# A change to a kernel

A Trainium2 kernel in Tile for eight cores. Each change is traced through the code before it is run; then its result is given, and at the end why.

## The inputs

From the reference program:

~~~python
D_MODEL = 1024
BATCH = 1
SEQ = 2048
DEPTH = 1
HEAD_DIM = 64
A_Q_HEADS = 8
A_KV_HEADS = 2
A_WINDOW = 128
B_GROUPS = ((128, 1), (512, 4), (2048, 16))
B_HEADS_PER_GROUP = 8
A_WIDTH = A_Q_HEADS * HEAD_DIM
B_WIDTH = B_HEADS_PER_GROUP * HEAD_DIM
N_BRANCHES = 2
N_BUCKETS = 32
MAX_DISTANCE = 1024
REL_HEADS = A_Q_HEADS + len(B_GROUPS) * B_HEADS_PER_GROUP
PROJ_SIZES = (A_WIDTH, A_KV_HEADS * HEAD_DIM, A_KV_HEADS * HEAD_DIM,
              len(B_GROUPS) * B_WIDTH, len(B_GROUPS) * B_WIDTH, len(B_GROUPS) * B_WIDTH,
              A_WIDTH, B_WIDTH, N_BRANCHES * D_MODEL)
IN_WIDTH = sum(PROJ_SIZES)
EPS = 1e-6
NEG_INF = -1e30
kernel_name = "hybrid_gated_window_dilated_attention_block"
_drawn_inputs = setup_float32
def setup_float32(seed: int = 0) -> dict:
    key = jax.random.key(0)
    ks = jax.random.split(key, 16)
    f32 = jnp.float32
    x = jax.random.normal(ks[0], (BATCH, SEQ, D_MODEL), f32)
    norm_gain = 1.0 + 0.02 * jax.random.normal(ks[1], (DEPTH, D_MODEL), f32)
    w_in = jax.random.normal(ks[2], (DEPTH, D_MODEL, IN_WIDTH), f32) * D_MODEL ** -0.5
    q_norm_a = 1.0 + 0.02 * jax.random.normal(ks[3], (DEPTH, HEAD_DIM), f32)
    k_norm_a = 1.0 + 0.02 * jax.random.normal(ks[4], (DEPTH, HEAD_DIM), f32)
    q_norm_b = 1.0 + 0.02 * jax.random.normal(ks[5], (DEPTH, HEAD_DIM), f32)
    k_norm_b = 1.0 + 0.02 * jax.random.normal(ks[6], (DEPTH, HEAD_DIM), f32)
    sink_a = 0.5 * jax.random.normal(ks[7], (DEPTH, A_Q_HEADS), f32)
    rel_bias = 0.5 * jax.random.normal(ks[8], (N_BUCKETS, REL_HEADS), f32)
    w_branch_a = jax.random.normal(ks[9], (DEPTH, A_WIDTH, D_MODEL), f32) * A_WIDTH ** -0.5
    w_branch_b = jax.random.normal(ks[10], (DEPTH, B_WIDTH, D_MODEL), f32) * B_WIDTH ** -0.5
    b_merge = 0.1 * jax.random.normal(ks[11], (DEPTH, N_BRANCHES, D_MODEL), f32)
    w_out = jax.random.normal(ks[12], (DEPTH, D_MODEL, D_MODEL), f32) * D_MODEL ** -0.5
    return {"x": x, "norm_gain": norm_gain, "w_in": w_in, "q_norm_a": q_norm_a,
            "k_norm_a": k_norm_a, "q_norm_b": q_norm_b, "k_norm_b": k_norm_b,
            "sink_a": sink_a, "rel_bias": rel_bias, "w_branch_a": w_branch_a,
            "w_branch_b": w_branch_b, "b_merge": b_merge, "w_out": w_out}
def setup_float32(seed=0):
    import zlib
    import numpy as np
    out = dict(_drawn_inputs(seed))
    spreads = {}
    factors = {'norm_gain': 8.0,
     'q_norm_a': 8.0,
     'k_norm_a': 8.0,
     'q_norm_b': 8.0,
     'k_norm_b': 8.0,
     'sink_a': 8.0,
     'rel_bias': 3.027,
     'b_merge': 8.0}
    for name, (base, spread) in spreads.items():
        noise = np.random.default_rng([zlib.crc32(name.encode()), seed]).standard_normal(out[name].shape)
        drawn = base * np.exp(spread * noise) if base else spread * noise
        out[name] = jnp.asarray(drawn.astype(out[name].dtype))
    for name, factor in factors.items():
        out[name] = (out[name] * factor).astype(out[name].dtype)
    return out
def setup_inputs():
    return {k: jnp.asarray(v).astype(jnp.bfloat16) for k, v in setup_float32(0).items()}
~~~

## The kernel

This version passes the check below.

~~~python
import math
import ml_dtypes
import numpy as np
import concourse.bass as bass
from concourse import mybir
from concourse.dve_ops import TENSOR_TENSOR_REDUCE, TENSOR_TENSOR_REDUCE_ADD_MIN
from concourse.libnrt import PhysicalAddress, get_dma_mask_from_physical
from concourse.masks import make_identity
from concourse.replica_groups import logical_to_physical_core_id
F32 = mybir.dt.float32
BF = mybir.dt.bfloat16
FH = mybir.dt.float16
AF = mybir.ActivationFunctionType
OP = mybir.AluOpType
AX = mybir.AxisListType
PSUM = bass.MemoryType.PSUM
DRAM = bass.MemoryType.DRAM
S = 2048
D = 1024
NT = 16
KD = 8
EPS = 1e-6
NEG = -1e30
ALL = [list(range(8))]
DIL = (1, 1, 4, 16)
HALF = (128, 64, 64, 64)
def input_shard_spec():
    return {"sink_a": (None, ("core_a", "core_b", "hbm"))}
def _bucket(rel):
    half = 16
    me = 8
    n = np.abs(rel)
    nf = np.maximum(n, me).astype(np.float32)
    large = me + (
        np.log(nf / np.float32(me)).astype(np.float32)
        / np.float32(math.log(1024 / me))
        * np.float32(half - me)
    ).astype(np.int32)
    large = np.minimum(large, half - 1)
    return (rel > 0).astype(np.int32) * half + np.where(n < me, n, large)
def _onehots():
    oh = np.zeros((33, 4, 512), np.float32)
    j = np.arange(512)
    rel = j - 255
    for g in range(4):
        ok = np.abs(rel) <= HALF[g]
        b = _bucket(rel * DIL[g])
        oh[b[ok], g, j[ok]] = 1.0
        oh[32, g, j[~ok]] = 1.0
    return oh.astype(ml_dtypes.bfloat16)
def kernel(tc, ins, outs):
    nc = tc.nc
    x = ins["x"]
    out = outs[0]
    w_in = ins["w_in"]
    pid = nc.partition_id()
    PE = nc.tensor
    oh_dram = nc.inline_tensor(_onehots(), name="bucket_onehot")
    from contextlib import ExitStack
    with ExitStack() as st:
        cst = st.enter_context(tc.tile_pool(name="cst", bufs=1))
        dram = st.enter_context(tc.tile_pool(name="dram", bufs=1, space=DRAM))
        wk = st.enter_context(tc.tile_pool(name="wk", bufs=2))
        pp = st.enter_context(tc.tile_pool(name="pp", bufs=2, space=PSUM))
        xn = cst.tile([128, 2, D], BF, name="xn", tag="wmg")
        po = nc.sync.snap(pid + 0)
        pa = nc.scalar.snap(pid + 0)
        for j, h, c in ((0, 0, 0), (0, 1, 3), (1, 0, 1), (1, 1, 2)):
            eng, o = (nc.scalar, pa) if h else (nc.sync, po)
            eng.dma_start(
                xn[64 * h : 64 * h + 64, j, :],
                x[0, c * 512 : (c + 1) * 512, :].rearrange("(s i) d -> i s d", i=64)[:, bass.ds(o, 1), :].rearrange(
                    "i s d -> i (s d)"))
        rows = cst.tile([32, 128], BF, name="rows")
        nc.vector.memset(rows[:], 0.0)
        nc.sync.dma_start(rows[0:8, :], ins["norm_gain"][0, :].rearrange("(k p) -> k p", p=128))
        wraw = cst.tile([128, KD, 896], BF, name="wraw", tag="w16a")
        kv = (pid >> 2) * 64
        hd = pid * 64
        def load_w(eng, slot, base, o, n):
            o = eng.snap(o)
            for g in range(n):
                eng.dma_start(
                    wraw[:, :, (slot + g) * 64 : (slot + g + 1) * 64],
                    w_in[0, :, base + 512 * g : base + 512 * g + 512][:, bass.ds(o, 64)].rearrange(
                        "(k p) c -> p k c", p=128),
                )
        load_w(nc.scalar, 0, 0, hd, 1)
        load_w(nc.scalar, 1, 768, hd, 3)
        load_w(nc.scalar, 4, 512, kv, 1)
        load_w(nc.scalar, 5, 2304, hd, 3)
        load_w(nc.scalar, 8, 640, kv, 1)
        load_w(nc.scalar, 9, 3840, hd, 3)
        load_w(nc.scalar, 12, 5376, hd, 2)
        rbh = cst.tile([33, 4], BF, name="rbh")
        nc.vector.memset(rbh[:], NEG)
        nc.sync.dma_start(
            rbh[0:32, :], ins["rel_bias"][:, :].rearrange("b (g h) -> b g h", h=8)[:, :, bass.ds(po, 1)].rearrange(
                "b g h -> b (g h)"))
        oh = cst.tile([33, 4, 512], BF, name="oh", tag="yT")
        nc.sync.dma_start(oh[:], oh_dram[:, :, :])
        hTo = cst.tile([128, 4, 64, KD], FH, name="hTo", tag="hTo")
        hT = cst.tile([128, 4, 8, 64 * KD], FH, name="hT", tag="big")
        xst = ExitStack()
        cc = xst.enter_context(tc.collective(replica_groups=ALL, shared_outs=[hT[:]], sems=4))
        order = ExitStack()
        order.enter_context(tc.manual_schedule(engines={mybir.EngineType.Pool}))
        idf = cst.tile([128, 128], F32, name="idf")
        make_identity(nc, idf[:])
        idb = cst.tile([128, 128], BF, name="idb")
        nc.vector.tensor_copy(idb[:], idf[:])
        idh = cst.tile([128, 128], FH, name="idh")
        eye = nc.vector.tensor_copy(idh[:], idf[:])
        mhalf = cst.tile([128, 8], F32, name="mhalf")
        nc.gpsimd.memset(mhalf[:], -0.5)
        zer = cst.tile([128, 512], BF, name="zer")
        nc.vector.memset(zer[:], 0.0)
        qz = [cst.tile([128, S], FH, name=f"qz{g}") for g in range(4)]
        for g in range(4):
            lo = 64 if g in (0, 2) else 0
            (nc.vector if g < 2 else nc.gpsimd).memset(qz[g][lo : lo + 64, :], 0.0)
        warm = cst.tile([128, 1], F32, name="warm")
        nc.scalar.activation(warm[:], idf[:, 0:1], AF.Tanh)
        def warm_up(n):
            for i in range(n):
                wps = pp.tile([128, 512], F32, name="wps", tag="pq")
                PE.matmul(wps[:], idb[:], zer[:], start=True, stop=True)
        warm_up(6)
        gain = cst.tile([128, KD], F32, name="gain")
        so = cst.tile([128, 2], F32, name="so")
        ro = cst.tile([128, 2], F32, name="ro")
        xop = []
        def put_rows(c):
            j, h = ((0, 0), (1, 0), (1, 1), (0, 1))[c]
            return nc.vector.tensor_tensor(
                hTo[:, c, :, :].rearrange("p i k -> p k i"), xop[j][:, :, 64 * h : 64 * h + 64],
                gain[:].unsqueeze(2).to_broadcast([128, KD, 64]), op=OP.mult)
        for j in range(2):
            junk = wk.tile([128, D], BF, name="junk", tag="ptS")
            with tc.issue_after(eye.ins):
                nc.vector.custom_op(
                    TENSOR_TENSOR_REDUCE, out=junk[:], in0=xn[:, j, :], in1=xn[:, j, :],
                    s0=EPS, s1=1.0 / D, accum_out=so[:, j : j + 1])
            nc.gpsimd.tensor_tensor(ro[:, j : j + 1], so[:, j : j + 1], mhalf[:, 0:1], op=OP.pow)
            xh = wk.tile([128, D], FH, name="xh", tag="ptS")
            nc.vector.tensor_scalar_mul(xh[:], xn[:, j, :], ro[:, j : j + 1])
            ps = pp.tile([128, KD, 128], FH, name="xop", tag="tr")
            if j == 0:
                gps = pp.tile([128, 32], BF, name="gps", tag="acc", bufs=1)
                PE.transpose(gps[:], rows[:], idb[0:32, 0:32])
                nc.vector.tensor_copy(gain[:], gps[:, 0:8])
            for k in range(KD):
                lastp = PE.transpose(ps[:, k, :], xh[:, k * 128 : (k + 1) * 128], idh[:])
            xop.append(ps)
            if j == 0:
                put_rows(0)
        for c in range(1, 4):
            last = put_rows(c)
        def send_rows(c):
            inc = cc.remote_dma_broadcast_einops(
                hT[:, c], hTo[:, c].rearrange("p i k -> p (i k)"), remote_sem=cc.sems[c], repeat="R p f -> S p R f")
            cc.wait_inc(cc.sems[c], inc, acquire=[hT[:, c]])
        send_rows(0)
        send_rows(1)
        late = ExitStack()
        late.enter_context(tc.issue_after(last.ins))
        late.enter_context(tc.issue_after(lastp.ins))
        hTv = hT[:].rearrange("p c r (i k) -> p (c r i) k", k=KD)
        rows2 = cst.tile([32, 128], BF, name="rows2")
        nc.vector.memset(rows2[:], 0.0)
        nc.sync.dma_start(rows2[8:24, :], ins["b_merge"][0].rearrange("g d -> (g d)").rearrange("(k p) -> k p", p=128))
        for col, nm in enumerate(("q_norm_a", "q_norm_b", "k_norm_a", "k_norm_b")):
            nc.sync.dma_start(
                rows2[24 + col : 25 + col, :].rearrange("p (h c) -> p h c", h=2),
                ins[nm][0:1, :].unsqueeze(1).to_broadcast([1, 2, 64]))
        sink_b = cst.tile([128, 1], BF, name="sink_b")
        nc.vector.memset(sink_b[:], 0.0)
        nc.sync.dma_start(sink_b[:], ins["sink_a"][0:1, 0:1].to_broadcast([128, 1]))
        cols = cst.tile([128, 32], F32, name="cols")
        bm = cst.tile([128, 16], F32, name="bm")
        hg = cst.tile([128, 2], F32, name="hg")
        sink = cst.tile([128, 1], F32, name="sink")
        def columns():
            bps = pp.tile([128, 32], BF, name="bps", tag="acc", bufs=1)
            PE.transpose(bps[:], rows2[:], idb[0:32, 0:32])
            nc.vector.tensor_copy(cols[:], bps[:])
            nc.vector.tensor_scalar_mul(bm[:], cols[:, 8:24], 0.5)
            nc.vector.scalar_tensor_tensor(hg[:], cols[:, 24:26], 0.125, cols[:, 26:28], op0=OP.mult, op1=OP.mult)
            nc.vector.tensor_copy(sink[:], sink_b[:])
        kT = cst.tile([128, 2, S], FH, name="kT", tag="kT")
        va = cst.tile([128, NT, 66], BF, name="va")
        vs1 = cst.tile([128, 17, 66], BF, name="vs1")
        vs4 = cst.tile([128, 4, 5, 66], BF, name="vs4")
        vs16 = cst.tile([128, 16, 66], BF, name="vs16")
        nc.gpsimd.memset(va[:, :, 64:65], 1.0)
        nc.gpsimd.memset(vs1[:, :, 64:65], 1.0)
        nc.gpsimd.memset(vs4[:, :, :, 64:65], 1.0)
        nc.gpsimd.memset(vs16[:, :, 64:65], 1.0)
        vd = dram.tile([2, S, 64], BF, name="vd")
        sgT = cst.tile([128, 2, 8, 128], BF, name="sgT")
        nd = [cst.tile([128, NT, 66], F32, name=f"nd{g}") for g in range(3)]
        comb = cst.tile([128, 2, NT, 66], F32, name="comb")
        nd.append(comb[:, 1])
        ndd = dram.tile([2, S, 66], F32, name="ndd")
        bias = [None] * 4
        def make_bias(g):
            bsk = dram.tile([128 * 512 + 512], BF, name=f"bsk{g}")
            lhs = wk.tile([33, 128], BF, name="rbrep")
            nc.vector.tensor_copy(lhs[:], rbh[:, g : g + 1].to_broadcast([33, 128]))
            pl = pp.tile([128, 512], F32, name="pl", tag="sc")
            PE.matmul(pl[:], lhs[:], oh[:, g, :], start=True, stop=True)
            lrep = wk.tile([128, 512], BF, name="lrep", tag="sb", bufs=4)
            nc.vector.tensor_copy(lrep[:], pl[:])
            nc.sync.dma_start(bsk[0 : 128 * 512].rearrange("(p j) -> p j", p=128), lrep[:])
            n = 384 if g == 0 else 256
            bt = cst.tile([128, n], BF, name=f"bias{g}")
            c0 = 255 - (128 if g == 0 else 64)
            src = bsk[c0 : c0 + 128 * 511].rearrange("(p j) -> p j", j=511)[:, 0:n]
            nc.sync.dma_start(bt[:], src)
            bias[g] = bt
        for g in range(4):
            make_bias(g)
        warm_up(6)
        late.close()
        qns = {}
        sgs = {}
        def proj_phases(t):
            pq = pp.tile([128, 512], F32, name="pq", tag="pq")
            for k in range(KD):
                lh = hTv[:, t * 128 : (t + 1) * 128, k]
                mm = PE.matmul(pq[:], lh, wraw[:, k, 0:512], start=(k == 0), stop=(k == KD - 1))
            sq = wk.tile([128, 512], F32, name="sq")
            nc.scalar.activation(sq[:], pq[:], AF.Square)
            s8 = wk.tile([128, 8], F32, name="s8")
            nc.vector.tensor_reduce(s8[:], sq[:].rearrange("p (h c) -> p h c", c=64), axis=AX.X, op=OP.add)
            nc.gpsimd.tensor_scalar(s8[:], s8[:], 1.0 / 64, EPS, op0=OP.mult, op1=OP.add)
            r8 = wk.tile([128, 8], F32, name="r8")
            nc.gpsimd.tensor_tensor(r8[:], s8[:], mhalf[:, 0:8], op=OP.pow)
            yield mm
            pv = pp.tile([128, 384], F32, name="pv", tag="pv", bufs=1)
            for k in range(KD):
                lh = hTv[:, t * 128 : (t + 1) * 128, k]
                PE.matmul(pv[:], lh, wraw[:, k, 512:896], start=(k == 0), stop=(k == KD - 1))
            vz = wk.tile([128, 6, 64], BF, name="vz", bufs=3)
            nc.scalar.activation(vz[:], pv[:].rearrange("p (h c) -> p h c", c=64), AF.Copy)
            th = wk.tile([128, 2, 64], F32, name="th")
            nc.scalar.activation(th[:], pv[:, 256:384].rearrange("p (h c) -> p h c", c=64), AF.Tanh, scale=0.5)
            qn = wk.tile([128, 512], FH, name="qn", bufs=4)
            nc.vector.tensor_tensor(
                qn[:].rearrange("p (h c) -> p h c", c=64), pq[:].rearrange("p (h c) -> p h c", c=64),
                r8[:].unsqueeze(2).to_broadcast([128, 8, 64]), op=OP.mult)
            qns[t] = qn
            sg = wk.tile([128, 2, 64], BF, name="sg", bufs=4)
            nc.vector.scalar_tensor_tensor(sg[:], th[:], 1.0, vz[:, 4:6, :], op0=OP.add, op1=OP.mult)
            sgs[t] = sg
            nc.gpsimd.tensor_copy(va[:, t, 0:64], vz[:, 0, :])
            nc.gpsimd.tensor_copy(vs1[(64 if t else 0) : (128 if t else 64), t, 0:64], vz[0:64, 1, :])
            nc.gpsimd.tensor_copy(vs1[0:64, t + 1, 0:64], vz[64:128, 1, :])
            nc.sync.dma_start(
                vd[:, t * 128 : (t + 1) * 128, :].rearrange("g p d -> p g d"), vz[:, 2:4, :])
            if t % 4 == 1:
                c = t // 4
                if c == 0:
                    nc.sync.dma_start(vs4[0:64, :, 0, 0:64], vd[0, 0:256, :].rearrange("(p r) d -> p r d", r=4))
                else:
                    s4 = 512 * c - 256
                    nc.sync.dma_start(
                        vs4[:, :, c, 0:64], vd[0, s4 : s4 + 512, :].rearrange("(p r) d -> p r d", r=4))
            if t == NT - 1:
                nc.sync.dma_start(vs4[0:64, :, 4, 0:64], vd[0, S - 256 : S, :].rearrange("(p r) d -> p r d", r=4))
                nc.sync.dma_start(vs16[:, :, 0:64], vd[1, :, :].rearrange("(p r) d -> p r d", r=16))
            yield
        def qk_pair(i):
            cs = slice(i * 256, (i + 1) * 256)
            ps = pp.tile([128, 4, 256], FH, name="qkp", tag="tr")
            for b in range(4):
                for j in range(2):
                    PE.transpose(ps[:, b, j * 128 : (j + 1) * 128], qns[2 * i + j][:, b * 128 : (b + 1) * 128], idh[:])
            nc.vector.tensor_copy(kT[:, :, cs], ps[:, 2:4, :])
            nc.scalar.activation(qz[0][0:64, cs], ps[0:64, 0, :], AF.Copy, scale=hg[0:64, 0:1])
            nc.vector.tensor_scalar_mul(qz[1][64:128, cs], ps[64:128, 0, :], hg[64:128, 1:2])
            nc.scalar.activation(qz[2][0:64, cs], ps[0:64, 1, :], AF.Copy, scale=hg[0:64, 1:2])
            nc.vector.tensor_scalar_mul(qz[3][64:128, cs], ps[64:128, 1, :], hg[64:128, 1:2])
            pst = pp.tile([128, 256], BF, name="sgp", tag="tr")
            for j in range(2):
                PE.transpose(pst[:, j * 128 : (j + 1) * 128], sgs[2 * i + j][:].rearrange("p h c -> p (h c)"), idb[:])
            nc.vector.tensor_scalar_mul(
                sgT[:, :, i], pst[:].rearrange("p (n j) -> p j n", j=2), 0.5)
        def a_tile(t):
            k0 = max(0, t - 1)
            k1 = min(NT, t + 2)
            blocks = [((kb - k0) * 128, 128, va[:, kb, 0:65]) for kb in range(k0, k1)]
            return (0, t, qz[0][:, t * 128 : (t + 1) * 128], kT[:, 0, k0 * 128 : k1 * 128],
                    (k1 - k0) * 128, (k0 - t + 1) * 128, blocks)
        def win_tile(g, col, q_ap, k_fn, ln, j, vblk):
            lo = max(0, 128 * j - 64)
            hi = min(ln, 128 * j + 192)
            o = 64 if j == 0 else 128
            blocks = [(0, o, vblk(j, o)), (o, hi - lo - o, vblk(j + 1, hi - lo - o))]
            return (g, col, q_ap, k_fn(lo, hi), hi - lo, lo - (128 * j - 64), blocks)
        def g1_tile(t):
            return win_tile(1, t, qz[1][:, t * 128 : (t + 1) * 128], lambda lo, hi: kT[:, 0, lo:hi], S, t,
                            lambda b, rows: vs1[0:rows, b, 0:65])
        def g4_tile(m):
            j, r = divmod(m, 4)
            k4 = kT[:, 1, :].rearrange("p (n r) -> p r n", r=4)
            q4 = qz[2][:].rearrange("p (n r) -> p r n", r=4)
            return win_tile(2, m, q4[:, r, 128 * j : 128 * (j + 1)], lambda lo, hi: k4[:, r, lo:hi], 512, j,
                            lambda b, rows: vs4[0:rows, r, b, 0:65])
        def g16_tile(r):
            k16 = kT[:, 1, :].rearrange("p (n r) -> p r n", r=16)
            q16 = qz[3][:].rearrange("p (n r) -> p r n", r=16)
            return (3, r, q16[:, r, :], k16[:, r, :], 128, 64, [(0, 128, vs16[:, r, 0:65])])
        def attend(tiles):
            for phase in attend_phases(tiles):
                pass
        def attend_phases(tiles):
            n = len(tiles)
            bank = None
            probs = []
            scores = []
            for g, col, q_ap, k_ap, nk, b0, blocks in tiles:
                if bank is None or used + nk > 512:
                    bank = pp.tile([128, 512], F32, name="sps", tag="sc")
                    used = 0
                PE.matmul(bank[:, used : used + nk], q_ap, k_ap, start=True, stop=True)
                scores.append(bank[:, used : used + nk])
                used += nk
            for (g, col, q_ap, k_ap, nk, b0, blocks), ps in zip(tiles, scores):
                sb = wk.tile([128, 384], F32, name="sb", bufs=4)
                nm = nd[g][:, col, 65:66]
                nc.vector.custom_op(
                    TENSOR_TENSOR_REDUCE_ADD_MIN,
                    out=sb[:, 0:nk], in0=ps, in1=bias[g][:, b0 : b0 + nk],
                    s0=3.0e38, s1=-1.0, accum_out=nm)
                p = wk.tile([128, 384], FH, name="pr", bufs=4)
                nc.scalar.activation(p[:, 0:nk], sb[:, 0:nk], AF.Exp, bias=nm, scale=-1.0)
                probs.append(p)
            yield
            pt = pp.tile([128, 8, 128], FH, name="ptp", tag="tr")
            nb = 0
            where = []
            for (g, col, q_ap, k_ap, nk, b0, blocks), p in zip(tiles, probs):
                for o, rows, v_ap in blocks:
                    PE.transpose(pt[0:rows, nb, :], p[:, o : o + rows], idh[:])
                    where.append((nb, rows))
                    nb += 1
            ptS = wk.tile([128, 8, 128], FH, name="ptS", bufs=2)
            if all(rows == 128 for _, rows in where):
                nc.vector.tensor_copy(ptS[:, 0:nb, :], pt[:, 0:nb, :])
            else:
                for b, rows in where:
                    nc.vector.tensor_copy(ptS[0:rows, b, :], pt[0:rows, b, :])
            yield
            acc = pp.tile([128, 4, 65], F32, name="acc", tag="acc", bufs=1)
            nb = 0
            for i, (g, col, q_ap, k_ap, nk, b0, blocks) in enumerate(tiles):
                for bi, (o, rows, v_ap) in enumerate(blocks):
                    PE.matmul(acc[:, i, :], ptS[0:rows, nb, :], v_ap,
                              start=(bi == 0), stop=(bi == len(blocks) - 1))
                    nb += 1
            gs = [t[0] for t in tiles]
            if all(g == gs[0] for g in gs):
                c0 = tiles[0][1]
                dc = tiles[1][1] - c0
                nc.scalar.copy(nd[gs[0]][:, c0 : c0 + dc * (n - 1) + 1 : dc, 0:65], acc[:, 0:n, :])
            else:
                for i, t in enumerate(tiles):
                    nc.scalar.copy(nd[t[0]][:, t[1], 0:65], acc[:, i, :])
            yield
        def store_nd(g, c):
            if g == 1:
                d = ndd[0, c * 512 : (c + 1) * 512, :].rearrange("(t p) d -> p t d", p=128)
            else:
                d = ndd[1, c * 512 : (c + 1) * 512, :].rearrange("(p r) d -> p r d", r=4)
            nc.sync.dma_start(d, nd[g][:, 4 * c : 4 * c + 4, :])
        wmg = cst.tile([128, 2, KD, D], BF, name="wmg", tag="wmg")
        def after_x(dst):
            nc.gpsimd.tensor_copy(dst, hT[:, 3, 7, 511:512])
        def load_wmg(b):
            for i in range(2):
                after_x(wmg[:, b, 0, i * 512 : i * 512 + 1])
                nc.sync.dma_start(
                    wmg[:, b, :, i * 512 : (i + 1) * 512],
                    w_in[0, :, 6400 + b * D + i * 512 : 6400 + b * D + i * 512 + 512].rearrange(
                        "(k p) c -> p k c", p=128))
        xo = cst.tile([128, 2, D], BF, name="xo")
        hTg = cst.tile([128, 256 * KD], FH, name="hTg", tag="hTo")
        hTov = hTg[:].rearrange("p (n j k) -> p j n k", n=128, j=2)
        def load_xo():
            after_x(xo[:, 0, 0:1])
            after_x(xo[:, 1, 0:1])
            o = nc.sync.snap(pid * 256)
            xs = x[0, bass.ds(o, 256), :].rearrange("(n j) d -> j n d", j=2)
            for j in range(2):
                nc.sync.dma_start(xo[:, j, :], xs[j])
            o = nc.sync.snap(pid * 2048)
            nc.sync.dma_start(
                hTg[:], hT[:].rearrange("p c r f -> p (c r f)")[:, bass.ds(o, 2048)])
        gT = cst.tile([128, 16, 256], FH, name="gT")
        def gate_block(i):
            ps = pp.tile([128, 256], F32, name="mgp", tag="pq")
            for k in range(KD):
                PE.matmul(ps[:].rearrange("p (j n) -> p j n", j=2), wmg[:, i // 8, k, (i % 8) * 128 : (i % 8 + 1) * 128], hTov[:, :, :, k],
                          start=(k == 0), stop=(k == KD - 1))
            nc.scalar.activation(gT[:, i, :], ps[:], AF.Tanh, bias=bm[:, i : i + 1], scale=0.5)
        proj = [proj_phases(t) for t in range(NT)]
        for s in range(NT + 4):
            tiles = []
            i = s - 4
            if 0 <= i < NT:
                tiles += [a_tile(i), g1_tile(i)]
            m = s - 8
            if 0 <= m < NT:
                tiles.append(g4_tile(m))
            att = attend_phases(tiles) if tiles else iter(())
            next(att, None)
            if s < NT:
                mm = next(proj[s])
                if s == 1:
                    with tc.issue_after(mm.ins):
                        columns()
            if s % 2 == 0 and 2 <= s <= NT:
                qk_pair(s // 2 - 1)
            next(att, None)
            if s < NT:
                next(proj[s])
            next(att, None)
            if s in (1, 3):
                send_rows((s + 3) // 2)
            if s == 3:
                xst.close()
            if s == 5:
                load_wmg(0)
            if s == 6:
                load_xo()
            if s == 8:
                load_wmg(1)
            if 0 <= i < NT and i % 4 == 3:
                store_nd(1, i // 4)
            if 0 <= m < NT and m % 4 == 3:
                store_nd(2, m // 4)
        order.close()
        wlate = cst.tile([128, 2 * 4 * D + KD * D], BF, name="wlate", tag="big")
        wbr = wlate[:, 0 : 8 * D].rearrange("p (b h d) -> p b h d", b=2, h=4)
        wo = wlate[:, 8 * D :].rearrange("p (k d) -> p k d", k=KD)
        def load_wbr(b, after):
            v = ins["w_branch_b" if b else "w_branch_a"][0].rearrange("(u s p) d -> u p s d", u=2, p=64)
            nc.vector.tensor_copy(wbr[:, b, 0, 0:1], after)
            nc.sync.dma_start(wbr[0:64, b], v[b])
            nc.sync.dma_start(wbr[64:128, b], v[1 - b])
        attend([g4_tile(m) for m in range(12, 16)])
        store_nd(2, 3)
        load_wbr(0, vs16[:, 15, 63:64])
        yT = cst.tile([128, 2, 8, 128], BF, name="yT", tag="yT")
        yRA = cst.tile([128, 2, 8, 128], BF, name="yRA")
        yRB = cst.tile([128, 2, 8, 128], BF, name="yRB")
        yst = ExitStack()
        cy = yst.enter_context(
            tc.collective(replica_groups=ALL, shared_outs=[yRA[:], yRB[:]], sems=4, stream="y"))
        def exchange(b, j):
            hs = slice(64 * b, 64 * b + 64)
            dst = (yRB if b else yRA)[hs, j]
            inc = cy.remote_dma_broadcast_einops(
                dst, yT[hs, j], remote_sem=cy.sems[2 * b + j], rearrange="R p S f -> S p R f")
            cy.wait_inc(cy.sems[2 * b + j], inc, acquire=[dst])
        l16 = [cst.tile([128, 16, 66], F32, name=f"l16{g}", tag=f"nd{g + 1}") for g in range(2)]
        for g in range(2):
            nc.sync.dma_start(l16[g][:], ndd[g, :, :].rearrange("(p r) d -> p r d", r=16))
        load_wbr(1, l16[1][:, 15, 63:64])
        nc.vector.tensor_copy(wo[:, 0, 0:1], l16[1][:, 15, 63:64])
        nc.sync.dma_start(wo, ins["w_out"][0].rearrange("(k p) c -> p k c", p=128))
        n1, n4 = l16
        B65 = [128, 16, 65]
        m14 = comb[:, 0, :, 65]
        nc.vector.tensor_tensor(m14, n1[:, :, 65], n4[:, :, 65], op=OP.min)
        e2 = cst.tile([128, 2, 16], F32, name="e2")
        nc.vector.tensor_tensor(e2[:, 0], m14, n1[:, :, 65], op=OP.subtract)
        nc.vector.tensor_tensor(e2[:, 1], m14, n4[:, :, 65], op=OP.subtract)
        nc.scalar.activation(e2[:], e2[:], AF.Exp)
        nc.vector.tensor_tensor(n1[:, :, 0:65], n1[:, :, 0:65], e2[:, 0].unsqueeze(2).to_broadcast(B65), op=OP.mult)
        nc.gpsimd.tensor_tensor(n4[:, :, 0:65], n4[:, :, 0:65], e2[:, 1].unsqueeze(2).to_broadcast(B65), op=OP.mult)
        nc.vector.tensor_tensor(comb[:, 0, :, 0:65], n1[:, :, 0:65], n4[:, :, 0:65], op=OP.add)
        oBC = cst.tile([128, 4, 2, 4, 64], BF, name="oBC", tag="qz1")
        def merge(g):
            j, h = g // 2, g % 2
            o = slice(8 * h + j, 8 * h + j + 7, 2)
            mx, den = comb[:, :, o, 65], comb[:, :, o, 64]
            mm = wk.tile([128, 4], F32, name="mm")
            nc.vector.tensor_tensor(mm[:], mx[:, 0], mx[:, 1], op=OP.min)
            f2 = wk.tile([128, 2, 4], F32, name="f2")
            nc.vector.tensor_tensor(f2[:], mm[:].unsqueeze(1).to_broadcast([128, 2, 4]), mx, op=OP.subtract)
            nc.scalar.activation(f2[:], f2[:], AF.Exp)
            dd = wk.tile([128, 2, 4], F32, name="dd")
            nc.vector.tensor_tensor(dd[:], f2[:], den, op=OP.mult)
            ds = wk.tile([128, 4], F32, name="ds")
            nc.vector.tensor_tensor(ds[:], dd[:, 0], dd[:, 1], op=OP.add)
            nc.vector.reciprocal(ds[:], ds[:])
            nc.vector.tensor_tensor(f2[:], f2[:], ds[:].unsqueeze(1).to_broadcast([128, 2, 4]), op=OP.mult)
            nc.vector.tensor_tensor(
                oBC[:, g], comb[:, :, o, 0:64], f2[:].unsqueeze(3).to_broadcast([128, 2, 4, 64]), op=OP.mult)
            yp = pp.tile([128, 4, 128], F32, name="ypb", tag="sc")
            for r in range(4):
                for b in range(2):
                    PE.matmul(yp[64:128, r, :], oBC[:, g, b, r, :], idb[:],
                              start=(r == 0 and b == 0), stop=(b == 1), skip_group_check=True)
            r8 = slice(4 * h, 4 * h + 4)
            nc.vector.tensor_tensor(
                yT[64:128, j].rearrange("p s (q r) -> p (s q) r", r=8)[:, :, r8],
                yp[64:128].rearrange("p r q -> p q r"),
                sgT[64:128, j].rearrange("p s (u r) -> p (s u) r", r=8)[:, :, r8], op=OP.mult)
            if g % 2 == 1:
                exchange(1, j)
        for g in range(4):
            attend([g16_tile(8 * (g % 2) + 2 * r + g // 2) for r in range(4)])
            if g:
                merge(g - 1)
        merge(3)
        esk = cst.tile([128, NT], F32, name="esk")
        nc.scalar.activation(esk[:], nd[0][:, :, 65], AF.Exp, bias=sink[:], scale=1.0)
        nc.vector.tensor_tensor(esk[:], esk[:], nd[0][:, :, 64], op=OP.add)
        ca = cst.tile([128, NT], F32, name="ca")
        nc.vector.reciprocal(ca[:], esk[:])
        oa = cst.tile([128, NT, 64], BF, name="oa", tag="qz0")
        nc.gpsimd.tensor_tensor(oa[:], nd[0][:, :, 0:64], ca[:].unsqueeze(2).to_broadcast([128, NT, 64]), op=OP.mult)
        for c in range(4):
            yp = pp.tile([128, 512], F32, name="ypa", tag="pv", bufs=1)
            for j in range(4):
                PE.matmul(yp[0:64, j * 128 : (j + 1) * 128], oa[:, 4 * c + j, :], idb[:],
                          start=(j == 0), stop=True, skip_group_check=True)
            yv = yp[0:64, :].rearrange("p (n j) -> p j n", j=2)
            for j in range(2):
                nc.vector.tensor_tensor(
                    yT[0:64, j, 2 * c : 2 * c + 2].rearrange("p s n -> p (s n)"), yv[:, j],
                    sgT[0:64, j, 2 * c : 2 * c + 2].rearrange("p s n -> p (s n)"), op=OP.mult)
        for j in range(2):
            exchange(0, j)
            nc.scalar.copy(yRA[64:128, j, 0:4, :], yRA[0:64, j, 4:8, :])
        yst.close()
        for i in range(16):
            gate_block(i)
        taA = cst.tile([128, KD, 256], F32, name="taA")
        for i in range(0, KD, 2):
            pa = pp.tile([128, 2, 256], F32, name="pa", tag="tr")
            for u in range(2):
                for h in range(4):
                    PE.matmul(pa[:, u, :].rearrange("p (j n) -> p j n", j=2), wbr[:, 0, h, (i + u) * 128 : (i + u + 1) * 128], yRA[:, :, h, :],
                              start=(h == 0), stop=(h == 3))
            nc.vector.scalar_tensor_tensor(taA[:, i : i + 2], gT[:, i : i + 2, :], 1.0, pa[:], op0=OP.add, op1=OP.mult)
        mT = cst.tile([128, KD, 256], BF, name="mT", tag="kT")
        ob = cst.tile([128, 2, D], BF, name="ob", tag="qz3")
        full = cst.tile([128, 4, 7, 512], BF, name="full", tag="wmg")
        Pool, SP = mybir.EngineType.Pool, mybir.EngineType.SP
        with tc.collective(replica_groups=ALL, shared_outs=[full[:]], sems=4, stream="out") as cc:
            cc.wait_entry_barrier(synchronizes=[full[:]])
            for j in range(2):
                js = slice(j * 128, (j + 1) * 128)
                nc.vector.tensor_copy(yRB[0:64, j, 0:4, :], yRB[64:128, j, 4:8, :])
                for q in range(2):
                    pb = pp.tile([128, 4, 128], F32, name="pb", tag="tr")
                    for u in range(4):
                        i = 4 * q + u
                        for h in range(4):
                            PE.matmul(pb[:, u, :], wbr[:, 1, h, i * 128 : (i + 1) * 128], yRB[:, j, h, :],
                                      start=(u == 0 and h == 0), stop=(h == 3), skip_group_check=True)
                    tb = wk.tile([128, 4, 128], F32, name="tb", tag="sq")
                    nc.vector.scalar_tensor_tensor(
                        tb[:], gT[:, 8 + 4 * q : 12 + 4 * q, js], 1.0, pb[:], op0=OP.add, op1=OP.mult)
                    nc.vector.tensor_tensor(mT[:, 4 * q : 4 * q + 4, js], tb[:], taA[:, 4 * q : 4 * q + 4, js], op=OP.add)
                for hf in range(2):
                    cs = slice(hf * 512, (hf + 1) * 512)
                    ps = pp.tile([128, 512], F32, name="op", tag="sc")
                    for k in range(KD):
                        PE.matmul(ps[:], mT[:, k, js], wo[:, k, cs], start=(k == 0), stop=(k == KD - 1))
                    nc.vector.scalar_tensor_tensor(ob[:, j, cs], ps[:], 0.5, xo[:, j, cs], op0=OP.mult, op1=OP.add)
                    n = 2 * j + hf
                    for arm in tc.SwitchCoreId([Pool, SP], n=128):
                        r = arm.logical % 8
                        first = arm.logical - r
                        phys = [logical_to_physical_core_id(first + q, arm.node_id_4) for q in range(8)]
                        masks = [get_dma_mask_from_physical(p, phys[0]) for p in phys]
                        if r:
                            to = PhysicalAddress.from_phys(phys[0])
                            cc.remote_dma(full[:, n, r - 1, :], ob[:, j, cs], remote_sem=cc.sems[n],
                                          pid=to.pnc, routing_id=to.rid, dma_engine_mask=masks[r])
                        else:
                            inc = sum(bin(m).count("1") for m in masks[1:])
                            cc.wait_inc(cc.sems[n], inc, acquire=[full[:, n]])
                            ov = out[0, :, cs].rearrange("(s n j) d -> j n s d", s=8, j=2)[j]
                            nc.sync.dma_start(ov[:, 0, :], ob[:, j, cs])
                            nc.sync.dma_start(ov[:, 1:4, :], full[:, n, 0:3])
                            nc.sync.dma_start(ov[:, 4:8, :], full[:, n, 3:7])
~~~

## The check

Each version is built for the chip and then run in the instruction-level simulator with its race detector on. The run must end, and the outputs must be finite and agree with the reference within bounds. A version can fail by a data race, a semaphore race, a deadlock, NaN or inf, wrong values, a read of memory that it has not written, or a refusal by the build. The simulator fills memory that was never written with NaN and refuses most reads of bytes that still belong to an earlier tile. Tile gives a tile its slot at its first write; tiles of one tag take their slots in the order in which the code first writes them, while other ready work may be reordered; a deadlock over slots is found when the kernel is built.

## Change 1, to the kernel above

~~~diff
--- before.py
+++ after.py
@@ -161,7 +161,6 @@
                 hT[:, c], hTo[:, c].rearrange("p i k -> p (i k)"), remote_sem=cc.sems[c], repeat="R p f -> S p R f")
             cc.wait_inc(cc.sems[c], inc, acquire=[hT[:, c]])
         send_rows(0)
-        send_rows(1)
         late = ExitStack()
         late.enter_context(tc.issue_after(last.ins))
         late.enter_context(tc.issue_after(lastp.ins))
@@ -186,7 +185,6 @@
             nc.vector.tensor_copy(cols[:], bps[:])
             nc.vector.tensor_scalar_mul(bm[:], cols[:, 8:24], 0.5)
             nc.vector.scalar_tensor_tensor(hg[:], cols[:, 24:26], 0.125, cols[:, 26:28], op0=OP.mult, op1=OP.mult)
-            nc.vector.tensor_copy(sink[:], sink_b[:])
         kT = cst.tile([128, 2, S], FH, name="kT", tag="kT")
         va = cst.tile([128, NT, 66], BF, name="va")
         vs1 = cst.tile([128, 17, 66], BF, name="vs1")
@@ -404,8 +402,28 @@
                 PE.matmul(ps[:].rearrange("p (j n) -> p j n", j=2), wmg[:, i // 8, k, (i % 8) * 128 : (i % 8 + 1) * 128], hTov[:, :, :, k],
                           start=(k == 0), stop=(k == KD - 1))
             nc.scalar.activation(gT[:, i, :], ps[:], AF.Tanh, bias=bm[:, i : i + 1], scale=0.5)
+        yT = cst.tile([128, 2, 8, 128], BF, name="yT", tag="yT")
+        def finish_a(c):
+            t4 = slice(4 * c, 4 * c + 4)
+            esk = wk.tile([128, 4], F32, name="esk")
+            nc.scalar.activation(esk[:], nd[0][:, t4, 65], AF.Exp, bias=sink[:], scale=1.0)
+            nc.gpsimd.tensor_tensor(esk[:], esk[:], nd[0][:, t4, 64], op=OP.add)
+            ca = wk.tile([128, 4], F32, name="ca")
+            nc.vector.reciprocal(ca[:], esk[:])
+            oa = wk.tile([128, 4, 64], BF, name="oa")
+            nc.gpsimd.tensor_tensor(
+                oa[:], nd[0][:, t4, 0:64], ca[:].unsqueeze(2).to_broadcast([128, 4, 64]), op=OP.mult)
+            yp = pp.tile([128, 512], F32, name="ypa", tag="sc")
+            for j in range(4):
+                PE.matmul(yp[0:64, j * 128 : (j + 1) * 128], oa[:, j, :], idb[:],
+                          start=(j == 0), stop=True, skip_group_check=True)
+            yv = yp[0:64, :].rearrange("p (n j) -> p j n", j=2)
+            for j in range(2):
+                nc.vector.tensor_tensor(
+                    yT[0:64, j, 2 * c : 2 * c + 2].rearrange("p s n -> p (s n)"), yv[:, j],
+                    sgT[0:64, j, 2 * c : 2 * c + 2].rearrange("p s n -> p (s n)"), op=OP.mult)
         proj = [proj_phases(t) for t in range(NT)]
-        for s in range(NT + 4):
+        for s in range(NT):
             tiles = []
             i = s - 4
             if 0 <= i < NT:
@@ -417,7 +435,7 @@
             next(att, None)
             if s < NT:
                 mm = next(proj[s])
-                if s == 1:
+                if s == 2:
                     with tc.issue_after(mm.ins):
                         columns()
             if s % 2 == 0 and 2 <= s <= NT:
@@ -426,11 +444,12 @@
             if s < NT:
                 next(proj[s])
             next(att, None)
-            if s in (1, 3):
-                send_rows((s + 3) // 2)
-            if s == 3:
+            if s in (0, 2, 4):
+                send_rows(s // 2 + 1)
+            if s == 4:
                 xst.close()
             if s == 5:
+                nc.vector.tensor_copy(sink[:], sink_b[:])
                 load_wmg(0)
             if s == 6:
                 load_xo()
@@ -440,6 +459,8 @@
                 store_nd(1, i // 4)
             if 0 <= m < NT and m % 4 == 3:
                 store_nd(2, m // 4)
+            if s in (8, 12):
+                finish_a(s // 4 - 2)
         order.close()
         wlate = cst.tile([128, 2 * 4 * D + KD * D], BF, name="wlate", tag="big")
         wbr = wlate[:, 0 : 8 * D].rearrange("p (b h d) -> p b h d", b=2, h=4)
@@ -449,10 +470,14 @@
             nc.vector.tensor_copy(wbr[:, b, 0, 0:1], after)
             nc.sync.dma_start(wbr[0:64, b], v[b])
             nc.sync.dma_start(wbr[64:128, b], v[1 - b])
+        attend([g4_tile(m) for m in range(8, 12)])
+        store_nd(2, 2)
+        finish_a(2)
+        attend([g1_tile(i) for i in range(12, 16)])
+        store_nd(1, 3)
         attend([g4_tile(m) for m in range(12, 16)])
         store_nd(2, 3)
         load_wbr(0, vs16[:, 15, 63:64])
-        yT = cst.tile([128, 2, 8, 128], BF, name="yT", tag="yT")
         yRA = cst.tile([128, 2, 8, 128], BF, name="yRA")
         yRB = cst.tile([128, 2, 8, 128], BF, name="yRB")
         yst = ExitStack()
@@ -473,69 +498,55 @@
         n1, n4 = l16
         B65 = [128, 16, 65]
         m14 = comb[:, 0, :, 65]
+        e2 = cst.tile([128, 2, 16], F32, name="e2")
         nc.vector.tensor_tensor(m14, n1[:, :, 65], n4[:, :, 65], op=OP.min)
-        e2 = cst.tile([128, 2, 16], F32, name="e2")
-        nc.vector.tensor_tensor(e2[:, 0], m14, n1[:, :, 65], op=OP.subtract)
-        nc.vector.tensor_tensor(e2[:, 1], m14, n4[:, :, 65], op=OP.subtract)
+        nc.gpsimd.tensor_tensor(e2[:, 0], m14, n1[:, :, 65], op=OP.subtract)
+        nc.gpsimd.tensor_tensor(e2[:, 1], m14, n4[:, :, 65], op=OP.subtract)
         nc.scalar.activation(e2[:], e2[:], AF.Exp)
-        nc.vector.tensor_tensor(n1[:, :, 0:65], n1[:, :, 0:65], e2[:, 0].unsqueeze(2).to_broadcast(B65), op=OP.mult)
+        nc.gpsimd.tensor_tensor(n1[:, :, 0:65], n1[:, :, 0:65], e2[:, 0].unsqueeze(2).to_broadcast(B65), op=OP.mult)
         nc.gpsimd.tensor_tensor(n4[:, :, 0:65], n4[:, :, 0:65], e2[:, 1].unsqueeze(2).to_broadcast(B65), op=OP.mult)
-        nc.vector.tensor_tensor(comb[:, 0, :, 0:65], n1[:, :, 0:65], n4[:, :, 0:65], op=OP.add)
-        oBC = cst.tile([128, 4, 2, 4, 64], BF, name="oBC", tag="qz1")
-        def merge(g):
-            j, h = g // 2, g % 2
-            o = slice(8 * h + j, 8 * h + j + 7, 2)
-            mx, den = comb[:, :, o, 65], comb[:, :, o, 64]
-            mm = wk.tile([128, 4], F32, name="mm")
-            nc.vector.tensor_tensor(mm[:], mx[:, 0], mx[:, 1], op=OP.min)
-            f2 = wk.tile([128, 2, 4], F32, name="f2")
-            nc.vector.tensor_tensor(f2[:], mm[:].unsqueeze(1).to_broadcast([128, 2, 4]), mx, op=OP.subtract)
-            nc.scalar.activation(f2[:], f2[:], AF.Exp)
-            dd = wk.tile([128, 2, 4], F32, name="dd")
-            nc.vector.tensor_tensor(dd[:], f2[:], den, op=OP.mult)
-            ds = wk.tile([128, 4], F32, name="ds")
-            nc.vector.tensor_tensor(ds[:], dd[:, 0], dd[:, 1], op=OP.add)
-            nc.vector.reciprocal(ds[:], ds[:])
-            nc.vector.tensor_tensor(f2[:], f2[:], ds[:].unsqueeze(1).to_broadcast([128, 2, 4]), op=OP.mult)
-            nc.vector.tensor_tensor(
-                oBC[:, g], comb[:, :, o, 0:64], f2[:].unsqueeze(3).to_broadcast([128, 2, 4, 64]), op=OP.mult)
-            yp = pp.tile([128, 4, 128], F32, name="ypb", tag="sc")
-            for r in range(4):
-                for b in range(2):
-                    PE.matmul(yp[64:128, r, :], oBC[:, g, b, r, :], idb[:],
-                              start=(r == 0 and b == 0), stop=(b == 1), skip_group_check=True)
-            r8 = slice(4 * h, 4 * h + 4)
-            nc.vector.tensor_tensor(
-                yT[64:128, j].rearrange("p s (q r) -> p (s q) r", r=8)[:, :, r8],
-                yp[64:128].rearrange("p r q -> p q r"),
-                sgT[64:128, j].rearrange("p s (u r) -> p (s u) r", r=8)[:, :, r8], op=OP.mult)
-            if g % 2 == 1:
-                exchange(1, j)
-        for g in range(4):
-            attend([g16_tile(8 * (g % 2) + 2 * r + g // 2) for r in range(4)])
-            if g:
-                merge(g - 1)
-        merge(3)
-        esk = cst.tile([128, NT], F32, name="esk")
-        nc.scalar.activation(esk[:], nd[0][:, :, 65], AF.Exp, bias=sink[:], scale=1.0)
-        nc.vector.tensor_tensor(esk[:], esk[:], nd[0][:, :, 64], op=OP.add)
-        ca = cst.tile([128, NT], F32, name="ca")
-        nc.vector.reciprocal(ca[:], esk[:])
-        oa = cst.tile([128, NT, 64], BF, name="oa", tag="qz0")
-        nc.gpsimd.tensor_tensor(oa[:], nd[0][:, :, 0:64], ca[:].unsqueeze(2).to_broadcast([128, NT, 64]), op=OP.mult)
-        for c in range(4):
-            yp = pp.tile([128, 512], F32, name="ypa", tag="pv", bufs=1)
-            for j in range(4):
-                PE.matmul(yp[0:64, j * 128 : (j + 1) * 128], oa[:, 4 * c + j, :], idb[:],
-                          start=(j == 0), stop=True, skip_group_check=True)
-            yv = yp[0:64, :].rearrange("p (n j) -> p j n", j=2)
-            for j in range(2):
-                nc.vector.tensor_tensor(
-                    yT[0:64, j, 2 * c : 2 * c + 2].rearrange("p s n -> p (s n)"), yv[:, j],
-                    sgT[0:64, j, 2 * c : 2 * c + 2].rearrange("p s n -> p (s n)"), op=OP.mult)
+        nc.gpsimd.tensor_tensor(comb[:, 0, :, 0:65], n1[:, :, 0:65], n4[:, :, 0:65], op=OP.add)
+        for i in (12, 14):
+            attend([a_tile(i), a_tile(i + 1)])
+        finish_a(3)
         for j in range(2):
             exchange(0, j)
             nc.scalar.copy(yRA[64:128, j, 0:4, :], yRA[0:64, j, 4:8, :])
+        oBC = cst.tile([128, 2, 2, 8, 64], BF, name="oBC", tag="qz1")
+        def merge(j):
+            o = slice(j, 16, 2)
+            mx, den = comb[:, :, o, 65], comb[:, :, o, 64]
+            mm = wk.tile([128, 8], F32, name="mm")
+            nc.vector.tensor_tensor(mm[:], mx[:, 0], mx[:, 1], op=OP.min)
+            f2 = wk.tile([128, 2, 8], F32, name="f2")
+            nc.vector.tensor_tensor(f2[:], mm[:].unsqueeze(1).to_broadcast([128, 2, 8]), mx, op=OP.subtract)
+            nc.scalar.activation(f2[:], f2[:], AF.Exp)
+            dd = wk.tile([128, 2, 8], F32, name="dd")
+            nc.vector.tensor_tensor(dd[:], f2[:], den, op=OP.mult)
+            ds = wk.tile([128, 8], F32, name="ds")
+            nc.vector.tensor_tensor(ds[:], dd[:, 0], dd[:, 1], op=OP.add)
+            nc.vector.reciprocal(ds[:], ds[:])
+            nc.vector.tensor_tensor(f2[:], f2[:], ds[:].unsqueeze(1).to_broadcast([128, 2, 8]), op=OP.mult)
+            for h in range(2):
+                oh4 = slice(8 * h + j, 8 * h + j + 7, 2)
+                nc.vector.tensor_tensor(
+                    oBC[:, j, :, 4 * h : 4 * h + 4], comb[:, :, oh4, 0:64],
+                    f2[:, :, 4 * h : 4 * h + 4].unsqueeze(3).to_broadcast([128, 2, 4, 64]), op=OP.mult)
+                yp = pp.tile([128, 4, 128], F32, name="ypb", tag="sc")
+                for r in range(4):
+                    for b in range(2):
+                        PE.matmul(yp[64:128, r, :], oBC[:, j, b, 4 * h + r, :], idb[:],
+                                  start=(r == 0 and b == 0), stop=(b == 1), skip_group_check=True)
+                r8 = slice(4 * h, 4 * h + 4)
+                nc.vector.tensor_tensor(
+                    yT[64:128, j].rearrange("p s (q r) -> p (s q) r", r=8)[:, :, r8],
+                    yp[64:128].rearrange("p r q -> p q r"),
+                    sgT[64:128, j].rearrange("p s (u r) -> p (s u) r", r=8)[:, :, r8], op=OP.mult)
+            exchange(1, j)
+        for j in range(2):
+            for h in range(2):
+                attend([g16_tile(8 * h + 2 * r + j) for r in range(4)])
+            merge(j)
         yst.close()
         for i in range(16):
             gate_block(i)
~~~

### Trace

1. Hunks in order.
- `send_rows(1)` leaves the prologue, and sends 1, 2 and 3 now run at s = 0, 2 and 4 (`hT`, `hTo`, `cc.sems`). `xst.close()` moves to s = 4.
- `columns()` moves to s = 2, and the `sink` copy leaves it for s = 5.
- `yT` (tag "yT") is created before the loop. New `finish_a(c)` uses wk tiles `esk`, `ca`, `oa` and a PSUM tile `ypa` on tag "sc".
- The main loop shrinks from `range(NT + 4)` to `range(NT)`.
- `finish_a` is called at s = 8 and 12, then after the loop. The remaining g4, g1 and a tiles also run after it.
- Several vector operations on `e2`, `n1` and `comb` go to gpsimd.
- `merge` takes j, `oBC` is reshaped, and `exchange(0, j)` now precedes `exchange(1, j)`.

2. Do the later sends still arrive before their readers? `hTv` flattens `(c r i)`, so chunk c holds tokens 512c to 512c+511, which are tiles 4c to 4c+3. Send 1 is at s = 0 and tile 4 is projected at s = 4. Send 2 is at s = 2 for tile 8, and send 3 at s = 4 for tile 12. Each has its own `cc.sems[c]` and `acquire=[hT[:, c]]`. `load_wmg(0)` at s = 5 reads `hT[:, 3, 7, 511:512]` after send 3. `hTg` shares tag "hTo" and is first written at s = 6, after the last send reads `hTo`. The order is kept.

3. Is `hg` written before `qk_pair(0)`? At s = 2 the code calls `next(proj[2])`, then `columns()`, and only then `qk_pair(0)`. The tag "acc" sequence stays `gps`, `bps`, `acc`, since the first attention tile comes at s = 4. `sink` is written at s = 5 and first read by `finish_a(0)` at s = 8. `bm` is read only by the gate blocks after the loop. All three have their writer first.

4. `yT` on tag "yT" follows `oh`, which is 4 * 512 * 2 = 4096 bytes, and `yT` is 2 * 8 * 128 * 2 = 4096 bytes. The last reader of `oh` is `make_bias(3)`, before the loop, and the first write of `yT` is in `finish_a(0)`. The slot can pass on.

5. Does `finish_a` find its `nd[0]` columns? With i = s - 4, columns 0 to 4 are complete after the third phase at s = 8, so `t4` = 0:4 is ready. At s = 12 columns up to 8 exist, so 4:8 is ready. The loop ends at s = 15 with i = 11, so `finish_a(2)` has 8:12. The last four come from the a tiles 12 to 15 before `finish_a(3)`. For `nd[0]` the coverage is complete.

6. Which tiles and stores did the loop drop? i now stops at 11 and m = s - 8 stops at 7. Dropped are a 12–15, g1 12–15 and g4 8–11; g4 12–15 was already outside. The added lines attend all of these, and `store_nd(1, 3)` and `store_nd(2, 2)` replace the lost stores. The attention list is whole.

7. What else ran in iterations 16 to 19? The projections are guarded by `s < NT`, so they lose nothing. The other guard is `if s % 2 == 0 and 2 <= s <= NT:` followed by `qk_pair(s // 2 - 1)`. By hand: s = 2 gives pair 0, s = 8 gives pair 3, s = 14 gives pair 6, and s = 16 gives pair 7. The new loop takes s = 0 to 15, so s = 16 never occurs. Is `qk_pair(7)` called elsewhere? The added lines after `order.close()` start with `attend([g4_tile(m) for m in range(8, 12)])`, and none of them calls `qk_pair`. So pair 7 never runs.

8. What does pair 7 alone write? With i = 7, `cs` = 1792:2048. The lost writes are `kT[:, :, 1792:2048]`, the data halves of `qz[0..3]` in those columns, and `sgT[:, :, 7]`. The memsets of `qz` fill only the opposite 64 partitions, `qz[g][lo : lo + 64, :]`, so they do not replace these writes. `kT` and `sgT` have no memset. `kT` is the first tile on tag "kT" (`mT` comes later), so no other write supplies its columns.

9. Where is the first read of them?
- In the loop, a tile 11 reads keys to block 12, that is to 1664.
- g1 tile 11 reads to 128 * 11 + 192 = 1600.
- g4 tiles 8 to 11 have j = 2, keys n = 192 to 447 with stride 4, hence tokens below 1792, and queries n = 256 to 383, below 1536. They are safe.
- g1 tile 12 reads `kT[:, 0, 1472:1728]`, which is safe. Tile 13 has lo = 1600 and hi = 1856, so its matmul streams `kT[:, 0, 1792:1856]`, which nobody wrote.
- g1 tiles 14 and 15 also take `qz[1][64:128, 1792:2048]` as the stationary operand, equally unwritten.

The trouble therefore begins in `attend([g1_tile(i) for i in range(12, 16)])`, and g4 12–15, a 13–15, all g16 tiles and `finish_a(3)` with `sgT[:, :, 7]` repeat it. No schedule can change this, because the writer is absent.

10. Remaining places, briefly. The new gpsimd operations (`e2`, `n1`, `n4`, `comb`, `esk`, `oa`) touch SBUF only; the Trainium skill's PSUM page bars GpSimd from PSUM, and `ypa` is read by vector instead. `ypa` on "sc" takes one bank of 128 x 512 fp32, equal to the other tiles there, and the four matmuls write disjoint columns with `start` only on the first.

11. `oBC` on tag "qz1" is 2 * 2 * 8 * 64 * 2 = 4096 bytes, the size of `qz1`, and it is first written after all g1 tiles. `exchange` uses sems 2b + j, four distinct ones, so reversing b does not merge counts. `merge(j)` with `o = slice(j, 16, 2)` uses heads j, j+2 up to j+14, and `oh4` picks four per h, which matches the g16 tiles attended just before.

12. Weighing. Nothing before the loop's end shows a build refusal, a slot cycle or an unordered access. The certain fault is the lost `qk_pair(7)`: g1 tile 13 will read key columns never written. Those bytes are NaN-filled in the simulator, so NaN scores would be the consequence if the read itself were let through. The read comes first, so the forecast is a read of unwritten memory, with NaN as the nearest alternative label.

Verdict before the run: it reads memory that it has not written, or goes out of bounds (chance of passing: 2 in 100).

### Result

The version read memory that it had not written, or went out of bounds.

~~~text
concourse.bass_interp.WorkerFailure: Worker process crashed during simulation: 1 (exit code 1), 2 (exit code 1), 3 (exit code 1), 4 (exit code 1), 5 (exit code 1), 6 (exit code 1), 7 (exit code 1), 8 (exit code 1)
Worker 1 raised RuntimeError: Attempt to read data for sbuf tensor kT_236 (id: 36) accessed memory that's partially uninitialized
(The other workers' errors are in this exception's `raised`, and on stderr.)
~~~

## Trying a fix

Steps 7 to 9 already found this fault. The `kT_236` that workers 1 to 8 read partly uninitialized is the `kT` whose columns 1792:2048 only `qk_pair(7)` writes. `range(NT)` drops s = 16, its only call. The call has to return after both phases of projections 14 and 15 and before `g1_tile(13)`; it also supplies `qz` and `sgT[:, :, 7]`.

~~~diff
--- before.py
+++ after.py
@@ -471,4 +471,5 @@
             nc.sync.dma_start(wbr[0:64, b], v[b])
             nc.sync.dma_start(wbr[64:128, b], v[1 - b])
+        qk_pair(NT // 2 - 1)
         attend([g4_tile(m) for m in range(8, 12)])
         store_nd(2, 2)
~~~

`NT // 2 - 1` is 7, and `qns` and `sgs` of 14 and 15 exist and still hold their four-deep slots. The added call writes every missing column of `kT`, `qz` and `sgT` before its first reader. It takes two more turns on the PSUM tag "tr", both released by plain copies, and no new space. The remaining risk is a fault in the reordered exchanges or in the late merge, which the crash would have hidden; their counts, columns and slots agree with the code. Chance of passing: 89 in 100.

The patched version passed the check.

The run confirms that the one added call suffices; the patched version was not run on a chip. The patch cures the fault and keeps the shorter loop; pair 7 now stands outside the loop's phases. Two wordings are off: only worker 1's error names `kT_236`, while the message gives the others just "exit code 1"; and "released by plain copies" overlooks the scaled reads, such as `nc.vector.tensor_scalar_mul(qz[1][64:128, cs], ...)`.

## Why change 1 failed

The code decides this: a value needs a writer before its first reader, and no wait or order between engines can stand in for a missing write. In the starting kernel the bound `NT + 4` let the guard `2 <= s <= NT` reach its last trip, one past the last projection. That trip protected the tail tiles.

A chip would be harmed too (not run): the matmuls would use whatever bytes lay in those SBUF columns as keys and queries, so scores and outputs for the last tokens, and for earlier queries whose windows reach those keys (in g16 from token 768 on), would be wrong.

The trace in hindsight. The forecast was right, with the right cause. Step 7 decided it, by running the guard by hand and searching the added lines; steps 8 and 9, which list the lost columns and the first reader, hold as well. That g1 tile 13 is the reader that was refused is likely, since the message names the tensor and not the instruction.

Two descriptions slip. Step 11 calls the entries of `slice(j, 16, 2)` heads, while that axis of `comb` holds the 16 token residues that `g16_tile(r)` attends, for the core's one head. Step 10 lists `n4` among the new gpsimd operations, while the `n4` multiply was on gpsimd before the change and `n4` is only an operand of the new ones.

The result settles that the read is refused before any NaN score forms. The patched version passed, so the rest of the change, moved sends and reordered exchanges included, hid no second fault that the check finds.

To carry over. When a software-pipelined loop is shortened and its tail is unrolled by hand, list every guarded call with its last trip number, and check that each trip cut off is replaced before its first reader.
